# A change to a kernel

A Trainium2 kernel in Tile. Each change is traced through the code before it is run; then its result is given, and at the end why.

## The reference

~~~python
import numpy as np
def setup_inputs():
    batch, c, h, w = (16, 64, 64, 64)
    window_size = 8
    stride = 4
    return {'x': np.random.randn(batch, c, h, w).astype(np.float32), 'window_size': window_size, 'stride': stride}
def reference(x: np.ndarray, window_size: int, stride: int) -> np.ndarray:
    batch, c, h, w = x.shape
    n_h = (h - window_size) // stride + 1
    n_w = (w - window_size) // stride + 1
    result = np.zeros((batch, n_h, n_w, c, window_size, window_size), dtype=np.float32)
    for i in range(n_h):
        for j in range(n_w):
            h_start = i * stride
            w_start = j * stride
            result[:, i, j] = x[:, :, h_start:h_start + window_size, w_start:w_start + window_size].copy()
    return result
import numpy as _np_drawn
_drawn = setup_inputs
def setup_inputs():
    _np_drawn.random.seed(192896458)
    return _drawn()
~~~

## The kernel

This version passes the check below.

~~~python
from contextlib import ExitStack
import concourse.bass as bass
import concourse.tile as tile
from concourse import bass_utils, mybir
from concourse._compat import with_exitstack
@with_exitstack
def kernel_body(
    ctx: ExitStack,
    tc: tile.TileContext,
    x: bass.AP,
    window_size: int,
    stride: int,
    out: bass.AP,
):
    nc = tc.nc
    P = nc.NUM_PARTITIONS
    B, C, H, W = x.shape
    Bo, NH, NW, Co, WSo, WSo2 = out.shape
    WS = int(window_size)
    ST = int(stride)
    assert Bo == B and Co == C and WSo == WS and WSo2 == WS
    f32 = mybir.dt.float32
    i32 = mybir.dt.int32
    ALU = mybir.AluOpType
    CH = 2
    HQ = P // (B * CH)
    CL = C // CH
    RB = H // HQ
    NSLOT = RB // ST
    NWIN = NH * NW
    CFREE = C * WS * WS
    HP = P // CH
    YB = 8
    NY = B // YB
    QP = YB * HQ
    assert HQ == 4 and WS == 2 * ST and QP == 32 and NSLOT == 4
    lpool = ctx.enter_context(tc.tile_pool(name="lpool", bufs=1))
    ipool = ctx.enter_context(tc.tile_pool(name="ipool", bufs=1))
    gpool = ctx.enter_context(tc.tile_pool(name="gpool", bufs=1))
    PAD = W // 2
    Lt = lpool.tile([P, CL, RB * W + PAD], f32)
    L = Lt[:, :, 0 : RB * W].rearrange("p c (r w) -> p c r w", r=RB)
    x_v = x.rearrange("(y b) (ch cl) (hq r) w -> ch y hq b cl (r w)", y=NY, ch=CH, hq=HQ)
    SMALL, SPLIT = 2, 6
    def load(eng, ch, y, q, c0, c1):
        p0 = ch * HP + y * QP + q
        eng.dma_start(out=L[p0 : p0 + QP - HQ + 1 : HQ, c0:c1, :, :], in_=x_v[ch, y, q, :, c0:c1, :])
    def itile(name):
        return ipool.tile([P, 1], i32, name=name)
    pi, tb, tq, tc_, te, tu, idx, idx_y, idx_lo, idx_hi = (
        itile(n) for n in ("pi", "tb", "tq", "tc", "te", "tu", "idx", "idx_y", "idx_lo", "idx_hi")
    )
    LF = 3 * CFREE // 2
    NR = NW * CFREE // LF
    assert NR * LF == NW * CFREE
    FAR = float(2 * B * NWIN)
    nc.gpsimd.iota(pi[:, :], pattern=[[0, 1]], base=0, channel_multiplier=1)
    def bits(d, shift, mask):
        nc.vector.tensor_scalar(out=d[:, :], in0=pi[:, :], scalar1=shift, scalar2=mask, op0=ALU.logical_shift_right, op1=ALU.bitwise_and)
    def mul(d, a, m):
        nc.vector.tensor_scalar(out=d[:, :], in0=a[:, :], scalar1=float(m), scalar2=None, op0=ALU.mult)
    def tt(d, a, b, op):
        nc.vector.tensor_tensor(out=d[:, :], in0=a[:, :], in1=b[:, :], op=op)
    def line_of(d, a, mult, add):
        nc.vector.tensor_scalar(out=d[:, :], in0=a[:, :], scalar1=float(mult), scalar2=float(add), op0=ALU.mult, op1=ALU.add)
    def far(d, a, value):
        nc.vector.tensor_scalar(out=d[:, :], in0=a[:, :], scalar1=float(value), scalar2=FAR, op0=ALU.is_equal, op1=ALU.mult)
    bits(tb, 2, B - 1)
    nc.vector.tensor_scalar(out=tq[:, :], in0=pi[:, :], scalar1=2, scalar2=NSLOT * (HQ - 1), op0=ALU.logical_shift_left, op1=ALU.bitwise_and)
    bits(tc_, 6, 1)
    bits(te, 0, HP + HQ - 1)
    mul(tb, tb, NH)
    tt(tb, tb, tq, ALU.add)
    tt(tu, tb, tc_, ALU.add)
    mul(idx, tu, NR)
    bits(tq, 5, 1)
    mul(tq, tq, 1 - YB * NWIN)
    mul(tu, tu, NW)
    tt(idx_y, tu, tq, ALU.add)
    far(tb, te, HP + HQ - 1)
    tt(idx_hi, idx, tb, ALU.add)
    far(te, te, HQ - 1)
    line_of(tc_, tc_, -2 * NR, NR)
    tt(te, te, tc_, ALU.add)
    tt(idx_lo, idx, te, ALU.add)
    NG = 3
    TC = CFREE // (RB * W)
    FC = (8, 7)
    CP = RB * W + PAD
    GG = gpool.tile([P, NG * LF], f32)
    assert sum(FC) * CP <= NG * LF
    S = [GG[:, ch * FC[0] * CP : (ch * FC[0] + FC[ch]) * CP].rearrange("p (c f) -> p c f", c=FC[ch])[:, :, 0 : RB * W].rearrange("p c (r w) -> p c r w", r=RB) for ch in range(CH)]
    x_b = x.rearrange("b (ch cl) (hq r) w -> ch hq b cl (r w)", ch=CH, hq=HQ)
    for q in range(HQ):
        for ch in range(CH):
            s = S[ch][QP + q : QP + q + (B - 1) * HQ + 1 : HQ]
            (nc.scalar, nc.sync)[ch].dma_start(out=s, in_=x_b[ch, q, :, 0 : FC[ch], :])
    for y in range(NY):
        for q in range(HQ):
            mid = (FC[0] + CL) // 2
            for c0, c1 in [(FC[0] + SMALL, mid), (mid, CL)] if y * HQ + q < SPLIT else [(FC[0] + SMALL, CL)]:
                load(nc.sync, 0, y, q, c0, c1)
            load(nc.gpsimd, 0, y, q, FC[0], FC[0] + SMALL)
            load(nc.gpsimd, 1, y, q, FC[1], CL)
    PC = TC // 2
    moves = [(y, ch, c) for y in range(NY) for ch in range(CH) for c in range(0, FC[ch], PC)]
    for n, (y, ch, c) in enumerate(moves):
        e = min(c + PC, FC[ch])
        f = slice(QP + y * QP, QP + (y + 1) * QP)
        d = slice(ch * HP + y * QP, ch * HP + (y + 1) * QP)
        copy = nc.vector.tensor_copy if n % 3 else nc.scalar.copy
        tc.keep_in_program_order(copy(out=L[d, c:e, :, :], in_=S[ch][f, c:e]))
    o_v = out.rearrange("b i j c r w -> (b i j) (c r w)")
    o_l = out.rearrange("b i j c r w -> (b i j c r w)").rearrange("(n f) -> n f", f=LF)
    nxt = [min(p + 1, 31) for p in range(32)]
    same = list(range(32))
    act, dve = nc.scalar.copy, nc.vector.tensor_copy
    def shf(out, in_, mask=same):
        nc.vector.stream_shuffle(out=out, in_=in_, mask=mask)
    def free(st):
        tc.declare_no_dep(st.ins, group="stores", reason="each store writes rows of its own")
        tc.add_to_no_dep_group("stores", st.ins)
    def scatter(g, ix, rows, first):
        f = rows.shape[1]
        st = nc.gpsimd.indirect_dma_start(
            out=rows,
            out_offset=bass.IndirectOffsetOnAxis(ap=ix[:, 0:1], axis=0),
            in_=g,
            in_offset=None,
            element_offset=first * f,
            bounds_check=rows.shape[0] - 1,
            oob_is_err=False,
        )
        free(st)
    EARLY = 3
    at = 0
    def tile_():
        nonlocal at
        at += 1
        if at <= EARLY:
            return GG[:, (at - 1) * CFREE : at * CFREE]
        n = (at - EARLY - 2) % NG
        return GG[:, n * LF : (n + 1) * LF]
    def halves(g, n):
        return g[:, 0 : n * CFREE // 2].rearrange("p (n c r w) -> p n c r w", n=n, c=CL, r=WS)
    def part(y, j):
        t = tile_()[:, 0:CFREE]
        g = halves(t, CH)
        order = [(d, ch) for ch in range(CH) for d in range(P // QP)]
        for n, (d, ch) in enumerate(order):
            s, dj = d // NY, d % NY
            cols = slice((j + dj) * ST, (j + dj) * ST + WS)
            f = (ch * NY + y) * QP
            tc.keep_in_program_order(
                (act if n % 3 == 0 else dve)(
                    out=g[d * QP : (d + 1) * QP, ch],
                    in_=L[f : f + QP, :, s * ST : s * ST + WS, cols],
                )
            )
        scatter(t, idx_y, o_v, j + y * YB * NWIN)
    def line(k):
        j, ch = 3 * k // CH, 3 * k % CH
        return (j, ch, slice(0, 3, 2), 2), (j + ch, 1 - ch, slice(1, 2), 1)
    def windows(f, c, r, j, m):
        v = L[f, c, r, j * ST : j * ST + WS]
        return bass.AP(tensor=v.tensor, offset=v.offset, ap=[v.ap[0], [ST, m], *v.ap[1:]])
    every = slice(0, CL)
    crossed = 0
    def plain(k):
        t = tile_()
        g = halves(t, 3)
        for half in range(CH):
            for j, ch, n, m in line(k):
                f = slice(ch * HP, (ch + 1) * HP)
                d = slice(half * HP, (half + 1) * HP)
                copy = (shf if m == 1 else act) if half == 0 else (dve if m == 2 else act)
                copy(out=g[d, n], in_=windows(f, every, slice(half * ST, half * ST + WS), j, m))
        scatter(t, idx, o_l, k)
    def cross(k):
        nonlocal crossed
        t = tile_()
        g = halves(t, 3)
        turn = 1 - crossed % 2
        crossed += 1
        lo, hi = slice(turn * HP, (turn + 1) * HP), slice((1 - turn) * HP, (2 - turn) * HP)
        s = NSLOT - 2
        for j, ch, n, m in line(k):
            f = slice(ch * HP, (ch + 1) * HP)
            act(out=g[lo, n], in_=windows(f, every, slice(s * ST, s * ST + WS), j, m))
            shf(out=g[hi, n, :, ST:WS], in_=windows(f, every, slice(0, ST), j, m), mask=nxt)
        for j, ch, n, m in line(k):
            f = slice(ch * HP, (ch + 1) * HP)
            dve(out=g[hi, n, :, 0:ST], in_=windows(f, every, slice((s + 1) * ST, RB), j, m))
        scatter(t, (idx_hi, idx_lo)[turn], o_l, s * NR + k)
    for n in range(EARLY):
        part(0, 2 * n)
    ready = 2 * EARLY * CFREE // LF
    for n in range(EARLY):
        plain(ready + n)
        part(1, 2 * n)
    rest = list(range(ready + EARLY, NR - 1))
    per = NR // len(rest)
    for n, k in enumerate(rest):
        plain(k)
        for m in range(n * per, (n + 1) * per):
            cross(m)
    ACT_C = 12
    o_e = out.rearrange("b i j c r w -> b i (j c r w)")
    for s in range(2):
        t = tile_()
        g = halves(t, 3)
        for j, ch, n, m in line(NR - 1):
            for y in range(NY):
                d = slice(QP + y * QP, QP + (y + 1) * QP)
                f = slice(ch * HP + y * QP, ch * HP + (y + 1) * QP)
                for c0, c1, copy in ((0, ACT_C, act), (ACT_C, CL, dve)):
                    copy(out=g[d, n, c0:c1], in_=windows(f, slice(c0, c1), slice(s * ST, s * ST + WS), j, m))
        free(nc.sync.dma_start(out=o_e[:, s : s + (HQ - 1) * NSLOT + 1 : NSLOT, (NR - 1) * LF : NR * LF], in_=t[QP : QP + HP]))
_INS = ['x', 'window_size', 'stride']
_OUTS = [((16, 15, 15, 64, 8, 8), 'float32')]
_NUMBERS = {'window_size': 8, 'stride': 4}
def kernel(**inputs):
    import numpy as _np
    import concourse.bacc as _bacc
    import concourse.tile as _tile
    from concourse import mybir as _mybir
    from concourse.bass_utils import run_bass_kernel_spmd as _run
    nc = _bacc.Bacc("TRN2", target_bir_lowering=False, num_devices=1)
    arrays, args = {}, []
    for name in _INS:
        if name in _NUMBERS:
            args.append(_NUMBERS[name])
            continue
        a = _np.ascontiguousarray(inputs[name])
        if a.dtype.kind in "iu":
            a = a.astype(_np.int64)
        arrays[f"in_{name}_dram"] = a
        args.append(nc.dram_tensor(f"in_{name}_dram", a.shape, _mybir.dt.from_np(a.dtype), kind="ExternalInput").ap())
    for i, (shape, dtype) in enumerate(_OUTS):
        dt = _mybir.dt.from_np(_np.dtype(dtype))
        args.append(nc.dram_tensor(f"out_{i}_dram", shape, dt, kind="ExternalOutput").ap())
    with _tile.TileContext(nc) as tc:
        kernel_body(tc, *args)
    r = _run(nc, [arrays], core_ids=[0])
    got = tuple(r.results[0][f"out_{i}_dram"] for i in range(len(_OUTS)))
    return got[0]
~~~

## The check

Each version is built for the chip and then run in the instruction-level simulator with its race detector on. The run must end, and the outputs must be finite and agree with the reference within bounds. A version can fail by a data race, a semaphore race, a deadlock, NaN or inf, wrong values, a read of memory that it has not written, or a refusal by the build. The simulator fills memory that was never written with NaN and refuses most reads of bytes that still belong to an earlier tile. Tile gives a tile its slot at its first write; tiles of one tag take their slots in the order in which the code first writes them, while other ready work may be reordered; a deadlock over slots is found when the kernel is built.

## Change 1, to the kernel above

~~~diff
--- before.py
+++ after.py
@@ -47,13 +47,17 @@
         eng.dma_start(out=L[p0 : p0 + QP - HQ + 1 : HQ, c0:c1, :, :], in_=x_v[ch, y, q, :, c0:c1, :])
     def itile(name):
         return ipool.tile([P, 1], i32, name=name)
-    pi, tb, tq, tc_, te, tu, idx, idx_y, idx_lo, idx_hi = (
-        itile(n) for n in ("pi", "tb", "tq", "tc", "te", "tu", "idx", "idx_y", "idx_lo", "idx_hi")
+    pi, tb, tq, tc_, te, tu, tz, idx, idx_y, idx_lo, idx_hi, idx_z = (
+        itile(n) for n in ("pi", "tb", "tq", "tc", "te", "tu", "tz", "idx", "idx_y", "idx_lo", "idx_hi", "idx_z")
     )
     LF = 3 * CFREE // 2
     NR = NW * CFREE // LF
     assert NR * LF == NW * CFREE
     FAR = float(2 * B * NWIN)
+    ZC = 12
+    ZF = ZC * WS * WS
+    NZ = NW * CFREE // ZF
+    assert NZ * ZF == NW * CFREE
     nc.gpsimd.iota(pi[:, :], pattern=[[0, 1]], base=0, channel_multiplier=1)
     def bits(d, shift, mask):
         nc.vector.tensor_scalar(out=d[:, :], in0=pi[:, :], scalar1=shift, scalar2=mask, op0=ALU.logical_shift_right, op1=ALU.bitwise_and)
@@ -73,6 +77,9 @@
     tt(tb, tb, tq, ALU.add)
     tt(tu, tb, tc_, ALU.add)
     mul(idx, tu, NR)
+    mul(idx_z, tu, NZ)
+    line_of(tz, tc_, -2 * B * NH * NZ, 2 * B * NH * NZ)
+    tt(idx_z, idx_z, tz, ALU.add)
     bits(tq, 5, 1)
     mul(tq, tq, 1 - YB * NWIN)
     mul(tu, tu, NW)
@@ -88,6 +95,7 @@
     FC = (8, 7)
     CP = RB * W + PAD
     GG = gpool.tile([P, NG * LF], f32)
+    Z = gpool.tile([P, ZF], f32)
     assert sum(FC) * CP <= NG * LF
     S = [GG[:, ch * FC[0] * CP : (ch * FC[0] + FC[ch]) * CP].rearrange("p (c f) -> p c f", c=FC[ch])[:, :, 0 : RB * W].rearrange("p c (r w) -> p c r w", r=RB) for ch in range(CH)]
     x_b = x.rearrange("b (ch cl) (hq r) w -> ch hq b cl (r w)", ch=CH, hq=HQ)
@@ -112,6 +120,7 @@
         tc.keep_in_program_order(copy(out=L[d, c:e, :, :], in_=S[ch][f, c:e]))
     o_v = out.rearrange("b i j c r w -> (b i j) (c r w)")
     o_l = out.rearrange("b i j c r w -> (b i j c r w)").rearrange("(n f) -> n f", f=LF)
+    o_z = out.rearrange("b i j c r w -> (b i j c r w)").rearrange("(n f) -> n f", f=ZF)
     nxt = [min(p + 1, 31) for p in range(32)]
     same = list(range(32))
     act, dve = nc.scalar.copy, nc.vector.tensor_copy
@@ -176,6 +185,9 @@
                 copy = (shf if m == 1 else act) if half == 0 else (dve if m == 2 else act)
                 copy(out=g[d, n], in_=windows(f, every, slice(half * ST, half * ST + WS), j, m))
         scatter(t, idx, o_l, k)
+    def ends():
+        act(out=Z[:, :].rearrange("p (c r w) -> p c r w", c=ZC, r=WS), in_=L[:, CL - ZC : CL, ST : ST + WS, (NW - 1) * ST : (NW - 1) * ST + WS])
+        scatter(Z, idx_z, o_z, NZ - 1)
     def cross(k):
         nonlocal crossed
         t = tile_()
@@ -204,18 +216,21 @@
         plain(k)
         for m in range(n * per, (n + 1) * per):
             cross(m)
+        if n == 0:
+            ends()
     ACT_C = 12
     o_e = out.rearrange("b i j c r w -> b i (j c r w)")
     for s in range(2):
         t = tile_()
         g = halves(t, 3)
+        e = LF - ZF if s == 1 else LF
         for j, ch, n, m in line(NR - 1):
             for y in range(NY):
                 d = slice(QP + y * QP, QP + (y + 1) * QP)
                 f = slice(ch * HP + y * QP, ch * HP + (y + 1) * QP)
                 for c0, c1, copy in ((0, ACT_C, act), (ACT_C, CL, dve)):
                     copy(out=g[d, n, c0:c1], in_=windows(f, slice(c0, c1), slice(s * ST, s * ST + WS), j, m))
-        free(nc.sync.dma_start(out=o_e[:, s : s + (HQ - 1) * NSLOT + 1 : NSLOT, (NR - 1) * LF : NR * LF], in_=t[QP : QP + HP]))
+        free(nc.sync.dma_start(out=o_e[:, s : s + (HQ - 1) * NSLOT + 1 : NSLOT, (NR - 1) * LF : (NR - 1) * LF + e], in_=t[QP : QP + HP, 0:e]))
 _INS = ['x', 'window_size', 'stride']
 _OUTS = [((16, 15, 15, 64, 8, 8), 'float32')]
 _NUMBERS = {'window_size': 8, 'stride': 4}
~~~

### Trace

1. The hunks, in order.
- Hunk 1: adds int32 `[128,1]` tiles `tz` and `idx_z` in `ipool`, each under its own name; adds `ZC = 12`, `ZF = 768`, `NZ = 15*4096/768 = 80`.
- Hunk 2: three VectorE instructions build `idx_z` from `tu` and `tc_`.
- Hunk 3: adds tile `Z`, `[128, 768]` fp32, in `gpool` (`bufs=1`).
- Hunk 4: adds DRAM view `o_z`, rows of 768 elements.
- Hunk 5: adds `ends()`: one ScalarE copy from `L` into `Z`, one indirect scatter from `Z` into `o_z` with `first = NZ - 1 = 79`.
- Hunk 6: calls `ends()` after the first trip of the `rest` loop; the final store for `s == 1` is cut to `e = LF - ZF = 5376` elements.

2. Constants. `P=128`, `HQ=4`, `CL=32`, `RB=16`, `CFREE=4096`, `LF=6144`, `NR=10`, `FAR=7200`. `80*768 = 61440`, so the new assert holds. `o_z` has `240*80 = 19200` rows, so `bounds_check = 19199`.

3. Space, because `Z` is added to a nearly full SBUF. Per partition:
- `Lt`: `32*(1024+32)*4 = 135168` bytes.
- `GG`: `3*6144*4 = 73728` bytes. Together with `Lt`: 208896.
- `Z`: `768*4 = 3072`, giving 211968.
- Twelve index tiles of 4 bytes per partition. SBUF tiles are padded to 32×128 B, which is 32 bytes on each of 128 partitions: `12*32 = 384`, giving 212352.

The Trainium skill, page "SBUF — State Buffer", gives 224 KiB active less 16 KiB descriptor scratch, about 208 KiB = 212992 bytes. The margin is a few hundred bytes. Could the padding be 128 bytes per partition instead? Then `12*128 = 1536` gives 213504, which is over. The earlier version fits under either reading (209216 or 210176), so it does not settle the question. A 4096-byte unit spread over 128 partitions is 32 bytes each, and that reading fits. The allocator's lines are not printed.

4. Tags. `Z` takes its default tag from the variable name, distinct from `GG`; `tz` and `idx_z` carry their own names. Each tag has one tile and one slot, so no tile waits for a release.

5. Index values. In `L`, partition `p = ch*64 + y*32 + bl*4 + q`, so `b = (p>>2)&15`, `q = p&3`, `ch = p>>6`. Then `tb = 15b + 4q`, `tc_ = ch`, `tu = 15b + 4q + ch`.
- Is `tu` read before `mul(tu, tu, NW)`? `mul(idx_z, tu, NZ)` is written directly after `mul(idx, tu, NR)`, above that line, so it sees the unscaled value.
- Is `tc_` still 0 or 1? `line_of(tc_, tc_, -2 * NR, NR)` comes later; `tz` reads the plain bit. Tile orders these read-then-write pairs.
- `tz = ch*(-38400) + 38400`: 38400 for `ch=0`, 0 for `ch=1`.
- `p=0`: `idx_z = 38400`, above 19199, skipped under `oob_is_err=False`. `p=63`: `tu = 237`, `idx_z = 57360`, skipped.
- `p=64`: `tu=1`, index 80, plus 79 gives row 159. `p=97` (`b=8`, `q=1`): `tu=125`, index 10000, row 10079. `p=127`: `tu=238`, index 19040, row 19119, in bounds whether the check is made before or after the offset.
- All values are below 2^24, so the fp32 ALU is exact. A skipped index times the row size, `57439*768*4` ≈ 176 million bytes, fits 32 bits. The 64 live rows are distinct.

6. What `ends()` copies. The input is `L[:, 20:32, 4:12, 56:64]`, shape `[128,12,8,8]`; the output view of `Z` is `p c r w` with `c=12`, `r=8`, `w=8`. Shapes agree, three free dims, both in SBUF starting at partition 0, fp32 on ScalarE: legal. Columns 56..63 lie inside `W=64`.

Who writes those bytes? For `ch=0`, `load(nc.sync, 0, y, q, ...)` covers channels 10..31; for `ch=1`, `load(nc.gpsimd, 1, y, q, FC[1], CL)` covers 7..31, over all `y`, `q` and `bl`. Channels 20..31 are therefore written on all 128 partitions, and Tile places the copy behind those loads. All of `Z` is written before the scatter reads it.

7. Does the data match the destination? Row `80*(15b+i) + 79` of `o_z` is the last 768 elements of output line `(b, i)`: `j = 14`, channels 52..63. For a live partition `i = 4q + 1`. The window needs image rows `4i = 16q+4` to `16q+11`, local rows 4..11 of block `q`: `ST : ST + WS`. Columns `14*4 = 56..63` match. Channels `32 + 20..31 = 52..63` match. The largest `i` is 13, below `NH`.

8. The cut store. `line(9)`: `j = 13`, `ch = 1`, giving `(13, 1, slice(0,3,2), 2)` and `(14, 0, slice(1,2), 1)`. Halves in `t`: `(j13, ch1)`, `(j14, ch0)`, `(j14, ch1)`; the last 768 elements are local channels 20..31 of the third.
- `s=0`: rows `0:13:4` = 0, 4, 8, 12; `e = 6144`; unchanged range 55296..61440.
- `s=1`: rows `1:14:4` = 1, 5, 9, 13; range 55296..60672; source `t[32:96, 0:5376]`, 64 partitions against `16*4` destination rows.

The gap 60672..61440 on rows 1, 5, 9, 13 is `79*768 = 60672` onward, exactly what step 7 fills. The copies into the unstored tail of `g` remain and are harmless.

9. Overlap among stores. `free(st)` drops ordering inside the group "stores", so could the new scatter write bytes another store writes? Line `k=9` of rows `4q+1` was written only by the final `s=1` store. `ready = 6*4096//6144 = 4`; `plain` runs 4, 5, 6, then `rest = [7, 8]`, never 9. `part` covers `j` up to 5. `cross(0..9)` uses `s = 2` and targets rows `4q+2` and `4q+3`. The `s=1` store now ends at 60672. No byte has two writers.

10. Neighbours. In the code the ScalarE copy follows the `act` calls of `cross(4)` and precedes those of `plain(8)`; it only reads `L` and writes `Z`, which no one else touches. `ends()` does not call `tile_()`, so `at` and the rotation through `GG` are unchanged. The scatter joins the GpSimd queue with dependencies on `Z` and `idx_z` only, both produced by instructions that wait on nothing later, so no cycle forms. `scatter` receives `Z` as a tile where other calls pass slices; how the builder treats that is not printed. No block is removed.

11. Weighing. Index arithmetic, coverage and disjointness all close. The riskiest new access is the unordered scatter into `o_z`, closed by `e = LF - ZF if s == 1 else LF` and by `tz` sending the `ch=0` partitions out of bounds. The remaining doubt is space: 212352 bytes of about 208 KiB, which would become a build refusal only under coarser padding. The forecast is a pass.

Verdict before the run: it passes the check (chance of passing: 80 in 100).

### Result

The version passed the check. It also gave the right result on a Trainium2 chip.

## Why change 1 passed

A near version read memory that it had not written, or went out of bounds:

~~~text
RuntimeError: Attempt to read data for sbuf tensor Z_100 (id: 20) accessed memory that's partially uninitialized
~~~

From that version to this one:

~~~diff
--- before.py
+++ after.py
@@ -187,5 +187,5 @@
         scatter(t, idx, o_l, k)
     def ends():
-        act(out=Z[HP:P, :].rearrange("p (c r w) -> p c r w", c=ZC, r=WS), in_=L[HP:P, CL - ZC : CL, ST : ST + WS, (NW - 1) * ST : (NW - 1) * ST + WS])
+        act(out=Z[:, :].rearrange("p (c r w) -> p c r w", c=ZC, r=WS), in_=L[:, CL - ZC : CL, ST : ST + WS, (NW - 1) * ST : (NW - 1) * ST + WS])
         scatter(Z, idx_z, o_z, NZ - 1)
     def cross(k):
~~~

The scatter in `ends()` names more of `Z` than it stores. `scatter(Z, idx_z, o_z, NZ - 1)` passes the whole tile as `in_=g`, all 128 partitions of 768 elements. `tz` adds 38400 on partitions 0..63, above `bounds_check` 19199, so only partitions 64..127 reach `o_z`.

The rule comes from the check and the message: every byte of the source operand must have been written, including rows whose destination index is out of bounds. The line `act(out=Z[:, :]..., in_=L[:, CL - ZC : CL, ...])` meets it. It fills all of `Z`, and its input, channels 20..31 of `L`, is loaded on both halves (10..31 for `ch=0`, 7..31 for `ch=1`).

The near version copied only `Z[HP:P, :]`. Partitions 0..63 had no writer, and the run stopped on `Z_100`, "partially uninitialized". The message names no instruction, but the scatter is the only reader of `Z`. The near version on a chip: not run.

The values hold because `e = LF - ZF` ends the `s == 1` store at element 60672 = 79·768, where the scatter's 768 elements begin on rows 1, 5, 9 and 13.

The trace in hindsight. Step 6 decided it: "All of `Z` is written before the scatter reads it". It did not say that the skipped partitions 0..63 need a writer too, and step 11 ranked store overlap as the riskiest access instead.

Step 10 is false in "`Z`, which no one else touches": `scatter(Z, idx_z, o_z, NZ - 1)` reads all 128 partitions. The numbers in steps 2, 3, 5, 7, 8 and 9 recount correctly.

Step 3 rested on unprinted allocator lines; the build shows that everything fits, without confirming the total 212352. Step 10 left open how the builder treats `Z` passed as a tile; the run shows it is accepted.

To carry over. When an indirect scatter drops partitions by pushing their indices past `bounds_check`, check that every partition named by `in_` has a writer before the scatter, not only the partitions that are stored.
